# A change to a kernel

A Trainium2 kernel in raw Bass. Each change is traced through the code before it is run; then its result is given, and at the end why.

## The inputs

From the reference program:

~~~python
D_MODEL = 1024
BATCH = 1
SEQ = 2048
DEPTH = 1
DEC_BATCH = 1
DEC_SEQ = 64
PAST_LEN = 1024
CHUNK = 64
D_CONV = 1024
CONV_W = 31
N_HEADS = 16
N_KV_HEADS = 4
HEAD_DIM = 64
GROUP = N_HEADS // N_KV_HEADS
D_ATTN = N_HEADS * HEAD_DIM
IDX_HEADS = 8
IDX_DIM = 64
TOPK_MAX = 256
N_BUCKETS = 32
MAX_DIST = 128
Q_BLOCK = 128
EPS = 1e-6
SPLITS = (2 * D_CONV, D_CONV, D_ATTN, N_KV_HEADS * HEAD_DIM, N_KV_HEADS * HEAD_DIM, D_ATTN,
          IDX_HEADS * IDX_DIM, IDX_DIM, IDX_HEADS, 2 * D_MODEL)
D_IN = 2 * D_CONV + D_CONV + 2 * D_ATTN + 2 * N_KV_HEADS * HEAD_DIM + IDX_HEADS * IDX_DIM + IDX_DIM + IDX_HEADS + 2 * D_MODEL
kernel_name = 'hybrid_conformer_dsa_stream_step'
_drawn_inputs = setup_inputs
def setup_inputs(seed: int = 0) -> dict:
    key = jax.random.key(seed)
    ks = jax.random.split(key, 22)
    def n(k, shape, s):
        return jax.random.normal(k, shape, jnp.float32) * s
    return {
        'x_prompt': n(ks[0], (BATCH, SEQ, D_MODEL), 1.0),
        'x_sample': n(ks[1], (DEC_BATCH, DEC_SEQ, D_MODEL), 1.0),
        'c_prompt': n(ks[2], (BATCH, D_MODEL), 1.0),
        'c_sample': n(ks[3], (DEC_BATCH, D_MODEL), 1.0),
        'cache_k': n(ks[4], (DEPTH, DEC_BATCH, PAST_LEN, N_KV_HEADS, HEAD_DIM), 1.0),
        'cache_v': n(ks[5], (DEPTH, DEC_BATCH, PAST_LEN, N_KV_HEADS, HEAD_DIM), 1.0),
        'cache_kidx': n(ks[6], (DEPTH, DEC_BATCH, PAST_LEN, IDX_DIM), 1.0),
        'state_conv': n(ks[7], (DEPTH, DEC_BATCH, CONV_W - 1, D_CONV), 0.5),
        'rel_bias': n(ks[8], (N_BUCKETS, N_HEADS), 0.5),
        'ada_w': n(ks[9], (DEPTH, D_MODEL, 3 * D_MODEL), D_MODEL ** -0.5),
        'ada_b': n(ks[10], (DEPTH, 3 * D_MODEL), 0.02),
        'norm_pre': 1.0 + n(ks[11], (DEPTH, D_MODEL), 0.05),
        'norm_post': 1.0 + n(ks[12], (DEPTH, D_MODEL), 0.05),
        'w_in': n(ks[13], (DEPTH, D_MODEL, D_IN), D_MODEL ** -0.5),
        'conv_w': n(ks[14], (DEPTH, CONV_W, D_CONV), CONV_W ** -0.5),
        'conv_b': n(ks[15], (DEPTH, D_CONV), 0.02),
        'conv_ln_g': 1.0 + n(ks[16], (DEPTH, D_CONV), 0.05),
        'conv_ln_b': n(ks[17], (DEPTH, D_CONV), 0.02),
        'w_conv_out': n(ks[18], (DEPTH, D_CONV, D_MODEL), D_CONV ** -0.5),
        'w_attn_out': n(ks[19], (DEPTH, D_ATTN, D_MODEL), D_ATTN ** -0.5),
        'w_out': n(ks[20], (DEPTH, D_MODEL, D_MODEL), D_MODEL ** -0.5),
    }
def setup_inputs(seed=0):
    import zlib
    import numpy as np
    out = dict(_drawn_inputs(seed))
    spreads = {}
    factors = {'conv_b': 3.937, 'conv_ln_b': 5.993}
    for name, (base, spread) in spreads.items():
        noise = np.random.default_rng([zlib.crc32(name.encode()), seed]).standard_normal(out[name].shape)
        drawn = base * np.exp(spread * noise) if base else spread * noise
        out[name] = __import__('jax').numpy.asarray(drawn.astype(out[name].dtype))
    for name, factor in factors.items():
        out[name] = (out[name] * factor).astype(out[name].dtype)
    return out
~~~

## The kernel

This version passes the check below. Parts that the changes do not touch are left out, as marked.

~~~python
import math
from contextlib import ExitStack
import numpy as np
import concourse.bass as bass
from concourse import mybir
F32 = mybir.dt.float32
F32R = mybir.dt.float32r
BF16 = mybir.dt.bfloat16
F16 = mybir.dt.float16
I32 = mybir.dt.int32
ALU = mybir.AluOpType
ACT = mybir.ActivationFunctionType
AX = mybir.AxisListType
ds = bass.ds
P = 128
D = 1024
KC = D // P
SEQ, DEC, PAST = 2048, 64, 1024
T = SEQ + DEC
NT = SEQ // P
# ... lines 21 to 23 left out
HEADS, KV, HD = 16, 4, 64
GROUP = HEADS // KV
# ... lines 26 to 29 left out
KEYS = SEQ + PAST + DEC
SKEYS = PAST + DEC
# ... lines 32 to 39 left out
ROWW = 2 * KV * HD + HD + IH
UPAD = STATE + SEQ + STATE + DEC
YW = UPAD - STATE
NEAR = 2 * P
BROW = NEAR + P - 1
NEG = -1e30
LOWEST = -3.0e38
MASKPAD = 64
KPAD = KEYS + MASKPAD
W = T // 2
# ... lines 50 to 61 left out
    half = NB // 2
# ... lines 63 to 72 left out
class Memory:
    def __init__(self, nc, ctx):
        self.nc, self.ctx = nc, ctx
        sb = lambda n, s, d=F32: ctx.enter_context(nc.sbuf_tensor(n, s, d))
        self.ident = sb("ident", [P, P])
        self.mean_ones = sb("mean_ones", [P, P])
        self.fold = sb("fold", [P, HD])
        self.ones = sb("ones", [P, 1])
        self.vecs = sb("vecs", [P, KC, NROWS])
        self.mod = sb("mod", [P, 3, KC, 2])
        self.mod_a = sb("mod_a", [P, KC, 2])
        self.gate_g = sb("gate_g", [P, KC, 2])
        self.rstd = sb("rstd", [P, NT + 1])
        self.wi = sb("wi", [P, NT + 1, IH])
        self.psum = [ctx.enter_context(nc.psum_tensor(f"psum{i}", [P, 2048], F32)) for i in range(2)]
# ... lines 88 to 93 stand in the diff
        self.end = self.base + size - 64
    def bank(self, n):
        return self.psum[n // 4][:, (n % 4) * 512:(n % 4 + 1) * 512]
    def signals(self, ctx, prefix):
# ... lines 98 to 101 left out
        def sem(name):
            held.append(self.nc.alloc_semaphore(name=prefix + name))
            return held[-1]
        ctx.callback(clear)
        return sem
    def high(self, parts):
        return (self.end - sum((int(np.prod(shape[1:])) * mybir.dt.size(dt) + 63) // 64 * 64 for shape, dt in parts)) // 64 * 64
    def layout(self, name, parts, at=None):
        at, out = self.base if at is None else at, []
        self.at = {}
        for k, (shape, dt) in enumerate(parts):
            size = int(np.prod(shape[1:])) * mybir.dt.size(dt)
            self.at[f"{name}{k}"] = at
            out.append(self.nc.alloc_sbuf_tensor_at(f"{name}{k}", shape, dt, offset=at))
            at += (size + 63) // 64 * 64
        assert at <= self.end, (name, at - self.end)
        return out
def setup_stage(nc, mem, x, w, scr):
    with ExitStack() as ctx:
        sem = mem.signals(ctx, "setup_")
        NA, AB = 6, 3
        parts = mem.layout("su", [
# ... lines 124 to 129 left out
        kc, kic, kct, kict, onehot, relb, brow, silu_c, ss, newton, wraw, mrow = parts[4 + AB:]
        s_vec, s_cache, s_bias = sem("vec"), sem("cache"), sem("bias")
# ... lines 132 to 136 left out
        s_ct, s_cte, s_store, s_b, s_be = sem("ct"), sem("cte"), sem("store"), sem("b"), sem("be")
# ... lines 138 to 141 left out
        def _(sp):
# ... lines 143 to 166 left out
        def _(act):
# ... lines 168 to 187 left out
        def _(pool):
# ... lines 189 to 304 left out
def row_stage(nc, mem, x, w, out, scr, xall, whi, wlo):
    with ExitStack() as ctx:
        sem = lambda n: ctx.enter_context(nc.semaphore("row_" + n))
        parts = mem.layout("rw", [([P, NT + 1, D], F32), ([P, KC, ROWW], F32R), ([P, KC, ROWW], F32R)]
                           + [([P, KC, P], F32)] * 2 + [([P, KC, P], F32R)] * 4
                           + [([P, ROWW], F32)] * 2 + [([P, 3, P], F32)] * 2)
        h, stage, kt = parts[3:5], parts[9:11], parts[11:13]
        half_acts = [([P, KC, W], F32R)] * 2
        kept = mem.layout("ha", half_acts, at=mem.high(half_acts))
        assert mem.high(half_acts) >= mem.base + sum((int(np.prod(part.shape[1:])) * 4 + 63) // 64 * 64 for part in parts)
        KEEP = W // P
        early = mem.layout("eq", [([P, KC, P], F32R)] * 4 + [([P, KC, P], F32)] * 4)
# ... lines 317 to 332 left out
        HALF = ROWW // 2
        WI = KVW + HD
        NTL = NT + 1
        tr = mem.psum[0][:, 0:D]
        zs = [[mem.bank(2 + 2 * b + k)[:, 0:HALF] for k in range(2)] for b in range(2)]
# ... lines 338 to 344 left out
            def high(t):
                act.wait_ge(s_h, t + 1)
                if t == 0:
                    act.wait_ge(mem.s_bias, 16)
                    act.wait_ge(mem.s_cache, 48)
                if t >= KEEP + 2:
                    act.wait_ge(s_mm, t - 1)
                    act.wait_ge(s_hid[t % 2], 32 * ((t - KEEP) // 2))
                if t == KEEP + 2:
                    act.wait_ge(s_tail, 32)
                nc.scalar.copy(parts_of(t)[0], h[t % 2][:]).then_inc(s_hi, 1)
# ... lines 356 to 505 left out
    def __init__(self, sections):
        self.sections, self.first = sections, [0]
        for _, steps in sections:
            self.first.append(self.first[-1] + steps)
# ... lines 510 to 520 left out
    def __init__(self, nc, sem, raw, whi, wlo, psum, ones):
        self.ones = ones[:].unsqueeze(2).to_broadcast([P, KC, P])
        self.nc, self.raw, self.whi, self.wlo, self.psum = nc, raw, whi, wlo, psum
        self.s_raw = [sem("raw0"), sem("raw1")]
        self.s_hi, self.s_split, self.s_mm, self.s_read = sem("hi"), sem("split"), sem("mm"), sem("read")
    def load(self, engine, b, before, src):
        if is_later(before):
            engine.wait_ge(self.s_split, 2 * before + b - 1)
        engine.dma_start(self.raw[b][:], src).then_inc(self.s_raw[b], 16)
# ... lines 530 to 537 left out
    def product(self, pe, b, before, ahi, alo, ready=None):
# ... lines 539 to 550 left out
    def __init__(self, engine, sem, done=0):
        self.engine, self.sem, self.done = engine, sem, done
# ... lines 553 to 556 left out
class Search:
    SCALAR = (15, 12, 14, 11, NT, 4, 3)
    VECTOR = (13, 9, 7, 2, 6, 10, 8, 5)
    ROUNDS = 32
    def __init__(self):
        order = self.SCALAR + self.VECTOR
        self.column = {t: j for j, t in enumerate(order)}
        assert sorted(order) == list(range(2, NT + 1))
def part_of(scores, t):
    return scores[:, score_offset(t):score_offset(t) + keys_of(t)[1]]
def count_signs(nc, act, search, scores, r, junks, cells, s_cand, s_sign):
    act.wait_ge(s_cand, r + 1)
    done = len(search.SCALAR) * r
    for k, t in enumerate(search.SCALAR):
# ... lines 571 to 573 left out
        nc.scalar.activation(junks[(done + k) % 2][:, 0:keys_of(t)[1]], part_of(scores, t), ACT.Sign,
                             bias=cells["candidate"][:, j:j + 1].bitcast(F32), scale=-1.0, accum_out=cells["count"][:, j:j + 1]).then_inc(s_sign, 1)
def select_keys(nc, dve, search, s_chain, s_cand, s_sign, scores, masks, cells, junk, equal, rank):
# ... lines 577 to 587 left out
    def reach(tiles, threshold, compare=ALU.is_lt):
        done = chain.done
# ... lines 590 to 615 left out
    plain, low, next_low, high, carry = (limbs[:, k, :] for k in range(5))
# ... lines 617 to 651 left out
def gate_stage(nc, mem, w, scr, kept, early):
    total = score_offset(NT) + SKEYS
    search = Search()
    with ExitStack() as ctx:
        sem = mem.signals(ctx, "gate_")
        ntk = NT - 1
        parts = mem.layout("gt", [([P, total], F32)] + [([P, W], F32)] * 4 + [([P, KC, P], F32)] * 2 + [([P, KC, P], F32R)] * 4)
# ... lines 659 to 662 left out
        at = mem.at["gt10"] + 4 * KC * P
        ki, *rest = mem.layout("gs", [([P, KEYS], F32R)] + [([P, QB, P], F32R)] * 4, at=at)
        qhi, qlo = rest[0:2], rest[2:4]
        ki_raw = nc.alloc_sbuf_tensor_at("gs_raw", [P, KEYS], F32, offset=at + KIW)
        assert at + 2 * KIW <= mem.high([([P, KC, W], F32R)] * 2)
        late = mem.layout("gl", [([P, W], F32)] + [([P, SEQ], BF16)] * 3 + [([P, SEQ], F16)]
                          + [([P, ntk], F32)] * 3 + [([P, ntk], I32)] * 4 + [([P, 1], I32), ([P, 5, ntk], I32)], at=at)
        ustage, junk, equal, junk2, rank = late[0:5]
        cells = {"count": late[5], "goal": late[6], "short": late[7], "value": late[8],
# ... lines 672 to 677 stand in the diff
        qi_hi = [nc.alloc_sbuf_tensor_at(f"gq_hi{b}", [P, W], F32R, offset=mem.base + (4 * total + 63) // 64 * 64 + 4 * W * b) for b in range(2)]
        qi_lo = [nc.alloc_sbuf_tensor_at(f"gq_lo{b}", [P, W], F32R, offset=mem.base + (4 * total + 63) // 64 * 64 + 4 * W * (2 + b)) for b in range(2)]
        relu = stage[2:4]
        UW, YH = STATE + SEQ + STATE + DEC - W, SEQ + STATE + DEC - W
        (masks, *conv) = mem.layout("cv", [([P, total + MASKPAD], BF16)] + [([P, UW], F32)] * 4 + [([P, YH], F32)] * 4)
# ... lines 683 to 687 left out
        s_second, s_ki, s_kis, s_qhi = sem("second"), sem("ki"), sem("kis"), sem("qhi")
        s_early, s_wfirst = sem("early"), [sem("wfirst0"), sem("wfirst1")]
# ... lines 690 to 696 left out
        s_qst, s_q = [sem("qst0"), sem("qst1")], [sem("q0"), sem("q1")]
        s_dot, s_relu, s_acc = sem("dot"), sem("relu"), sem("acc")
        s_chunk, s_wst, s_wld = sem("chunk"), [sem("wst0"), sem("wst1")], [sem("wld0"), sem("wld1")]
        s_store = [sem("store0"), sem("store1")]
# ... lines 701 to 708 left out
        QI, FRONT, E = 8, 6, 2
        order = ([("gm", i) for i in range(FRONT // 2)] + [("u", i) for i in range(KC)] + [("gm", i) for i in range(FRONT // 2, KC)]
                 + [(kind, i) for kind in ("gc", "ga", "q") for i in range(KC // 2)])
        pairs = [(half, kind, i) for half in range(2) for kind, i in order]
        half_pairs = len(order)
        BLOCKS = 2 * half_pairs
        PAIR0 = (QI - E) // 2
# ... lines 716 to 721 stand in the diff
            width = keys_of(t)[1]
            n = -(-width // 1024)
            return [(k * (width // n), width // n) for k in range(n)]
        dots_after = [0]
        for t, g in units:
# ... lines 727 to 753 left out
        def _(sp):
            def load(n):
                b = n % 2
                if n >= E + 4:
                    sp.wait_ge(pr.s_split, n - E - 1)
                if n >= QI + 2:
                    keep(n - QI - 2)
                if n < QI + BLOCKS:
                    sp.dma_start(raw[b][:], weights(n)).then_inc(pr.s_raw[b], 16)
# ... lines 763 to 780 left out
            def queries(k):
                t, g = units[k]
                n = P if t < NT else DEC
                if k == 0:
                    sp.wait_ge(s_kis, 2)
                for b in range(2):
                    sp.wait_ge(s_qst[b], 64 if (t + 1) * P <= W else 128)
                if k >= 2:
                    sp.wait_ge(s_dot, dots_after[k - 1])
                for part, name in ((qhi, "qih"), (qlo, "qil")):
                    for half in range(2):
                        sp.dma_start(part[k % 2][half * HD:(half + 1) * HD, :, 0:n].bitcast(F32),
                                     scr[name].rearrange("(h d) t -> d h t", d=HD)[:, QB * g:QB * (g + 1), t * P:t * P + n]).then_inc(s_q[k % 2], 16)
# ... lines 794 to 812 left out
            def conv_load(k):
                half, c = k // 4, 2 * (k % 4)
                for c, e in ((c, 2 * (k % 2)), (c + 1, 2 * (k % 2) + 1)):
# ... lines 816 to 818 left out
                    else:
                        sp.dma_start(u[e][:, 0:STATE + SEQ - W], rows[:, W - STATE:SEQ]).then_inc(s_uload[k % 2], 16)
                        sp.dma_start(u[e][:, UW - DEC:UW], rows[:, SEQ:T]).then_inc(s_uload[k % 2], 16)
# ... lines 822 to 831 left out
            for k in range(8):
                if k + 1 == 4:
                    sp.wait_ge(s_ustore, 16 * 2 * KC)
                if k:
# ... lines 836 to 841 stand in the diff
        @block.gpsimd
        def _(pool):
            def store(m):
                half, _, i = pairs[m]
# ... lines 846 to 877 left out
        def _(pe):
# ... lines 879 to 909 left out
            for k, (t, g) in enumerate(units):
                key0, width = keys_of(t)
                pe.wait_ge(s_q[k % 2], 64 * (k // 2 + 1))
                for h in range(QB):
                    for o, w_ in pieces_of(t):
                        if count >= 2:
                            pe.wait_ge(s_relu, count - 1)
                        for at, m in widths(0, w_):
                            keys = ki[:, key0 + o + at:key0 + o + at + m]
# ... lines 919 to 1058 left out
        def _(dve):
# ... lines 1060 to 1099 left out
            for k in range(8):
# ... lines 1101 to 1114 left out
                for k_ in range(CONV_W):
                    for e, (c, mine, to) in enumerate(both):
# ... lines 1117 to 1122 left out
                            ins = nc.vector.scalar_tensor_tensor(to[:, 0:width], mine[:, k_:k_ + width], tap, to[:, 0:width], ALU.mult, ALU.add)
                        ins.then_inc(s_tap, 1)
                        if step in gated_at:
# ... lines 1126 to 1132 stand in the diff
    RING = 3
    TILES = [t for k in range(NT // 2) for t in (k, NT - 1 - k)] + [NT]
    def __init__(self):
        self.units = [(g, t) for g in range(KV) for t in self.TILES]
        self.blocks = [-(-keys_of(t)[1] // P) for _, t in self.units]
        self.first, self.pairs = [], []
# ... lines 1139 to 1164 left out
        self.end = len(self.pairs) + self.LAG + 4
        self.steps = range(self.begin, self.end)
        self.chunks_at = {s: [x[1:] for x in placed if x[0] == s] for s in self.steps}
        done = [max(x[0] for x in placed if x[1] == u) for u in range(len(self.units))]
        at = lambda when: {s: [u for u, w in enumerate(when) if w == s] for s in self.steps}
# ... lines 1170 to 1189 left out
    def queries(self, u):
        return P if self.units[u][1] < NT else DEC
    def near(self, u):
# ... lines 1193 to 1197 left out
    def chunks(self, u):
        width = keys_of(self.units[u][1])[1]
        last = self.near(u)[0]
        rest = width - last
        n = -(-rest // 512)
        size = 320 if self.units[u][1] == NT else 512
        out = [(k, min(size, rest - k)) for k in range(0, rest, size)]
        assert len(out) == n
# ... lines 1206 to 1212 stand in the diff
    NTL = NT + 1
    VB = (SEQ + PAST) // P + 1
    GW = GROUP * HD
    VW = HD + 1
# ... lines 1217 to 1249 stand in the diff
        s_q, s_ga, s_st = [sem("q0"), sem("q1")], [sem(f"ga{i}") for i in range(3)], [sem("st0"), sem("st1")]
# ... lines 1251 to 1261 stand in the diff
        def buffer_free(engine, u):
            if u >= 3:
                engine.wait_ge(s_S, plan.last[u - 3] + 1)
        @block.sync
        def _(sp):
            def group(g):
                cols = slice(g * HD, (g + 1) * HD)
                if g >= 1:
                    sp.wait_ge(s_ktmp, 4 * g)
                    sp.wait_ge(s_kst, g)
                if g >= 2:
                    end = NTL * (g - 1) - 1
# ... lines 1274 to 1290 stand in the diff
                if g:
                    heads = slice(g * GROUP, (g + 1) * GROUP)
                    sp.dma_start(bias[g % 2][:], scr["bias"][heads, P - 1:P - 1 + P * (BROW - 1)]
                                 .rearrange("h (q r) -> q h r", r=BROW - 1)[:, :, 0:NEAR]).then_inc(s_brow, 16)
                    bias_columns(g)
            def bias_columns(g):
                heads = slice(g * GROUP, (g + 1) * GROUP)
                for d in range(2):
                    at = NEAR - 1 - P * d
                    sp.dma_start(btl[g % 2][:, d, :].rearrange("p (h q) -> p h q", h=GROUP).bitcast(F32),
                                 scr["biasT"][heads, at:at + P * (BROW - 1)]
                                 .rearrange("h (k r) -> k h r", r=BROW - 1)[:, :, 0:P]).then_inc(s_b, 16)
            def queries(u):
                g, t = units[u]
                n = plan.queries(u)
                if u >= 2:
                    sp.wait_ge(s_query, 2 * (u - 1))
                for half in range(2):
                    sp.dma_start(qraw[u % 2][half * HD:(half + 1) * HD, 0:GROUP * n].rearrange("d (h t) -> d h t", h=GROUP),
                                 scr["q"][g * GW:(g + 1) * GW, t * P:t * P + n].rearrange("(h d) t -> d h t", d=HD)).then_inc(s_q[u % 2], 16)
            def gates(u):
# ... lines 1312 to 1315 left out
                sp.dma_start(ga[u % 3][:, :, 0:n],
                             scr["ga"][g * GW:(g + 1) * GW, t * P:t * P + n].rearrange("(c p) t -> p c t", p=P)).then_inc(s_ga[u % 3], 16)
            def store(u):
# ... lines 1319 to 1321 left out
                sp.dma_start(scr["a"][g * GW:(g + 1) * GW, t * P:t * P + n].rearrange("(c p) t -> p c t", p=P),
                             astage[u % 2][:, :, 0:n]).then_inc(s_st[u % 2], 16)
            for s in plan.steps:
# ... lines 1325 to 1331 stand in the diff
                for u in plan.gates_at[s]:
                    gates(u)
            for b in range(2):
# ... lines 1335 to 1384 stand in the diff
                nc.gpsimd.tensor_tensor(q2[u % 3][0:HD, :], qraw[u % 2][0:HD, :], qhi[u % 3][0:HD, :].bitcast(F32), ALU.subtract).then_inc(s_query, 1)
            def nears(u, piece=None):
                g, t = units[u]
                width, n, c0 = plan.near(u)
# ... lines 1389 to 1398 stand in the diff
                        pool.wait_ge(s_ring, plan.slot[("max",) + before + (len(plan.chunks(before[0])) - 1,)] + 1)
                    if width > n and h < 2:
                        nc.gpsimd.tensor_copy(near[e % 2][:, 0:width - n], masks[:, o:o + width - n])
                    nc.gpsimd.tensor_tensor(near[e % 2][:, width - n:width], bias[g % 2][:, h, c0:c0 + n],
# ... lines 1403 to 1415 stand in the diff
                u, mine = pairs[j]
                g, t = units[u]
                b = mine[k]
                n = GROUP * plan.queries(u)
                key0, width = keys_of(t)
                o = score_offset(t)
                keys = slice(key0 + b * P, key0 + (b + 1) * P)
                dst = st[j % 2][:, k, 0:n]
                if k == 0 and j >= 2:
# ... lines 1425 to 1430 stand in the diff
                nc.tensor.matmul(dst, k2[g % 2][0:VW, keys], q2[u % 3][0:VW, 0:n], start=False, stop=False)
                d = b - (plan.blocks[u] - 2)
                if d >= 0:
                    if u % NTL == 0:
                        pe.wait_ge(s_bias, 2 * g + 2)
# ... lines 1436 to 1442 left out
            def values(j, k):
# ... lines 1444 to 1455 left out
                end = b == plan.blocks[u] - 1
# ... lines 1457 to 1502 left out
                    last = nc.tensor.transpose(bank(("cols", u))[:, c * n:(c + 1) * n], orow[u % 2][0:n, c * P:(c + 1) * P], mem.ident[0:n, 0:n])
# ... lines 1504 to 1522 left out
                for u in plan.cols_at[s]:
                    columns(u)
# ... lines 1525 to 1538 stand in the diff
                if j is not None:
                    u, mine = pairs[j]
                    n = GROUP * plan.queries(u)
# ... lines 1542 to 1546 left out
                    nc.scalar.activation(phi[j % 3][:, 0:len(mine), 0:n], src, ACT.Exp).then_inc(s_phi, 1)
                for u in plan.shift_at[s]:
# ... lines 1549 to 1552 left out
                    nc.scalar.copy(q2[u % 3][HD:VW, 0:n], bank(("shift", u))[HD:VW, 0:n]).then_inc(s_aux, 1)
                for u in plan.copy_at[s]:
# ... lines 1555 to 1558 left out
                    nc.scalar.copy(accs[u % 2][:, 0:n], acc[0:VW, 0:n]).then_inc(s_acc, 1)
        @block.vector
        def _(dve):
            nc.vector.memset(masks[:, total:total + MASKPAD], NEG).then_inc(s_set, 1)
            nc.vector.tensor_copy(ident_r[:], mem.ident[:]).then_inc(s_set, 1)
# ... lines 1564 to 1582 stand in the diff
                k, w = plan.chunks(u)[c]
                o = score_offset(t) + k
                r = plan.slot[("max", u, h, c)]
                e = GROUP * u + h
                if c == len(plan.chunks(u)) - 1:
                    dve.wait_ge(s_near, e + 1)
# ... lines 1589 to 1596 left out
                nc.vector.tensor_tensor_reduce(out=junk[r % 2][:, 0:w], in0=bank(("max", u, h, c))[:, 0:w], in1=other, scale=1.0, scalar=LOWEST,
                                               op0=ALU.add, op1=ALU.max, accum_out=mx[:, u % 2, h, c:c + 1]).then_inc(s_ring, 1)
# ... lines 1599 to 1623 left out
                nc.vector.tensor_tensor(astage[u % 2][:, :, 0:n], bank(("cols", u))[:, 0:2 * n].rearrange("p (c q) -> p c q", c=2),
                                        ga[u % 3][:, :, 0:n], ALU.mult).then_inc(s_gate, 1)
# ... lines 1626 to 1643 left out
def branch_stage(nc, mem, x, w, out, scr):
# ... lines 1645 to 1648 left out
    BLOCKS = [(r, k, k % 2) for r in range(len(runs)) for k in range(KC)]
    HALVES = 2 * KC
    with ExitStack() as ctx:
        sem = lambda n: ctx.enter_context(nc.semaphore("br_" + n))
        parts = mem.layout("br", [([P, KC, W], F32R)] * 4 + [([P, KC, P], F32)] * 2 + [([P, KC, P], F32R)] * 4
# ... lines 1654 to 1669 left out
        s_first = [sem(f"first{c}") for c in range(KC)]
        s_fhi, s_flo = sem("fhi"), sem("flo")
        s_second, s_acts, s_merged = sem("second"), sem("acts"), sem("merged")
        s_gate, s_old, s_store = [sem("gate0"), sem("gate1")], [sem("old0"), sem("old1")], [sem("store0"), sem("store1")]
# ... lines 1674 to 1754 left out
            def high(q):
                half, at = q // NCH, cols(q)
                act.wait_ge(s_out, q + 1)
                nc.scalar.copy(acts[half][0][:, :, at], y[half][:, :, at]).then_inc(s_nhi, 1)
# ... lines 1759 to 1966 left out
def output_stage(nc, mem, x, out, scr, ready):
    with ExitStack() as ctx:
        sem = lambda n: ctx.enter_context(nc.semaphore("out_" + n))
        whi, wlo, gain, mhi0, mlo0, xt0 = ready
        parts = mem.layout("ou", [([P, KC, P], F32R)] * 2 + [([P, D], F32)] * 3 + [([P, 2], F32)] * 4, at=mem.base + 2 * KC * W * 4)
# ... lines 1972 to 1975 left out
        s_m, s_x, s_store = [sem("m0"), sem("m1")], [sem("x0"), sem("x1")], [sem("store0"), sem("store1")]
# ... lines 1977 to 1997 left out
        def _(sp):
            sp.wait_ge(mem.s_last, 32)
            def load(t, b, before):
                n = DEC if sample(t) else P
                if is_later(before):
                    sp.wait_ge(s_mm, t - 1)
                if b or is_later(before):
                    sp.dma_start(mlo[b][:, :, 0:n].bitcast(F32),
                                 scr["m2"].rearrange("(c p) t -> p c t", p=P)[:, :, ds(t * P, n)]).then_inc(s_m[b], 16)
                if is_later(before):
                    sp.wait_ge(s_y, t - 1)
                src = x["x_sample"][0] if sample(t) else x["x_prompt"][0, ds(t * P, P), :]
                if b or is_later(before):
                    sp.dma_start(xt[b][0:n, :], src).then_inc(s_x[b], 16)
            tiles(sp, load)
        @block.scalar
        def _(act):
            nc.scalar.preload_act_table(ACT.Sqrt)
            def high(t, b, before):
                act.wait_ge(s_m[b], 16 * (before + b))
                nc.scalar.copy(mhi[b][:], mlo[b][:].bitcast(F32)).then_inc(s_hi, 1)
# ... lines 2019 to 2027 left out
        def _(dve):
            def low(t, b, before):
# ... lines 2030 to 2057 left out
        def _(pe):
# ... lines 2059 to 2071 left out
        def _(pool):
            def store(t, b, before):
                pool.wait_ge(s_y, t + 1)
                dst, n = (out["y_sample"], DEC) if sample(t) else (out["y_prompt"][ds(t * P, P), :], P)
                pool.dma_start(dst, yt[b][0:n, :]).then_inc(s_store[b], 16)
            tiles(pool, store)
            pool.wait_ge(s_store[0], 16 * (NT // 2 + 1))
            pool.wait_ge(s_store[1], 16 * (NT // 2))
def build(nc, x, w, out, scr, upto=99, probe=None):
    with ExitStack() as ctx:
        mem = Memory(nc, ctx)
        xall, whi, wlo = setup_stage(nc, mem, x, w, scr)
# ... lines 2084 to 2094 stand in the diff
            output_stage(nc, mem, x, out, scr, ready)
SCRATCH = {"k": (KV * HD, KEYS), "ki": (HD, KEYS), "bias": (HEADS, P * BROW), "biasT": (HEADS, P * BROW + NEAR), "hhi": (P, KC, T), "hlo": (P, KC, T),
           "qih": (IH * HD, T), "qil": (IH * HD, T), "q": (D, T), "u": (D, T), "y": (D, YW), "gm": (2 * D, T), "gc": (D, T), "ga": (D, T),
           "a": (D, T), "m": (D, T), "m2": (D, T), "ws": (56, 2, P, KC * P), "rows": (HEADS, 2 * BROW)}
# ... lines 2099 to 2115 left out
    for name, shape, _ in OUTPUTS:
# ... lines 2117 to 2122 left out
~~~

## The check

Each version is built for the chip and then run in the instruction-level simulator with its race detector on. The run must end, and the outputs must be finite and agree with the reference within bounds. A version can fail by a data race, a semaphore race, a deadlock, NaN or inf, wrong values, a read of memory that it has not written, or a refusal by the build. The simulator fills memory that was never written with NaN and refuses most reads of bytes that still belong to an earlier tile.

## Change 1, to the kernel above

~~~diff
--- before.py
+++ after.py
@@ -88,6 +88,10 @@
         self.s_bias = nc.alloc_semaphore(name="bias_rows")
         self.s_cache = nc.alloc_semaphore(name="cache_rows")
         self.s_last = nc.alloc_semaphore(name="last_merged")
+        self.s_front = nc.alloc_semaphore(name="front_keys")
+        self.s_keys = nc.alloc_semaphore(name="first_keys")
+        self.s_near = nc.alloc_semaphore(name="first_bias")
+        self.s_first = [nc.alloc_semaphore(name=f"first_queries{u}") for u in range(2)]
         self.base = (nc.sbuf_base + 63) // 64 * 64
         size = nc.sbuf_usable_end - self.base - 64
         ctx.enter_context(nc.sbuf_tensor("arena", [P, size // 4 - 16], F32))
@@ -672,6 +676,9 @@
                  "candidate": late[9], "taken": late[10], "flip": late[11], "bit": late[12], "limbs": late[13]}
         assert mem.at["gl13"] + 20 * ntk <= mem.high([([P, KC, W], F32R)] * 2)
         junks = (junk2, rank)
+        ustage_end = mem.at["gl1"]
+        first = FirstGroup(nc, mem)
+        assert first.at >= ustage_end
         ahi, alo = kept
         early_hi, early_lo, early_raw = early
         second = mem.layout("gb", [([P, KC, W], F32R)] * 2)
@@ -716,6 +723,7 @@
         u_done = [sum(1 for p in pairs[:m] if p[1] == "u") for m in range(len(pairs) + 1)]
         o_done = [m - u_done[m] for m in range(len(pairs) + 1)]
         TAPS = 2 * (CONV_W + 1)
+        FETCH_AT = 6
         tiles = list(range(2, NT + 1))
         units = [(t, g) for t in tiles for g in range(IH // QB)]
         def pieces_of(t):
@@ -836,6 +844,13 @@
                     conv_store(k - 1)
                 if k + 1 < 8:
                     conv_load(k + 1)
+                if k == FETCH_AT:
+                    sp.wait_ge(mem.s_bias, 48)
+                    first.load(sp, scr)
+            for unit, done in ((0, o_done[half_pairs]), (1, o_done[len(pairs) - KC // 2 + 1])):
+                for b in range(2):
+                    sp.wait_ge(s_store[b], 16 * done)
+                first.queries(sp, scr, unit)
             conv_store(7)
             for b in range(2):
                 sp.wait_ge(s_ystore[b], 16 * KC)
@@ -1126,7 +1141,30 @@
                             gated(gated_at[step])
                         step += 1
                 dve.wait_ge(s_tap, base + TAPS)
-    return masks
+    return masks, first
+class FirstGroup:
+    FRONT = KPAD // 2
+    def __init__(self, nc, mem):
+        self.nc, self.mem = nc, mem
+        end = mem.high([([P, KC, W], F32R)] * 2)
+        after = (end + 4 * (KPAD - KEYS) - 4 * KPAD) // 64 * 64
+        self.at = after - 4 * GROUP * P * 2 - 4 * GROUP * NEAR
+        self.end = after + 4 * KPAD
+        assert after + 4 * KEYS <= end
+        *self.qraw, self.bias, self.keys = mem.layout("fg", [([P, GROUP * P], F32)] * 2 + [([P, GROUP, NEAR], F32), ([P, KPAD], F32R)], at=self.at)
+    def queries(self, sp, scr, u):
+        t = AttentionPlan.TILES[u]
+        for half in range(2):
+            sp.dma_start(self.qraw[u][half * HD:(half + 1) * HD, :].rearrange("d (h t) -> d h t", h=GROUP),
+                         scr["q"][0:GROUP * HD, t * P:(t + 1) * P].rearrange("(h d) t -> d h t", d=HD)).then_inc(self.mem.s_first[u], 16)
+    def load(self, sp, scr):
+        mem, cut, bias, keys = self.mem, self.FRONT, self.bias, self.keys
+        for half in range(2):
+            sp.dma_start(keys[half * HD:(half + 1) * HD, 0:cut].bitcast(F32), scr["k"][0:HD, 0:cut]).then_inc(mem.s_front, 16)
+        sp.dma_start(bias[:], scr["bias"][0:GROUP, P - 1:P - 1 + P * (BROW - 1)]
+                     .rearrange("h (q r) -> q h r", r=BROW - 1)[:, :, 0:NEAR]).then_inc(mem.s_near, 16)
+        for half in range(2):
+            sp.dma_start(keys[half * HD:(half + 1) * HD, cut:KEYS].bitcast(F32), scr["k"][0:HD, cut:KEYS]).then_inc(mem.s_keys, 16)
 class AttentionPlan:
     LAG = 2
     MOST = 4
@@ -1206,7 +1244,7 @@
         return out + [(rest, last)]
     def pair(self, s):
         return s if 0 <= s < len(self.pairs) else None
-def attention_stage(nc, mem, x, out, scr, masks):
+def attention_stage(nc, mem, x, out, scr, masks, first):
     total = score_offset(NT) + SKEYS
     plan = AttentionPlan()
     units, pairs = plan.units, plan.pairs
@@ -1217,33 +1255,25 @@
     Q4 = GROUP * P
     with ExitStack() as ctx:
         sem = lambda n: ctx.enter_context(nc.semaphore("att_" + n))
-        parts = mem.layout("at", [([P, total + MASKPAD], BF16)]
-                           + [([P, KPAD], F32R)] * 4
-                           + [([P, VB, 2, VW], F32R)] * 2
-                           + [([P, VB, HD], F32)]
-                           + [([P, GROUP, NEAR], F32)] * 2
-                           + [([P, 2, Q4], F32R)] * 4
-                           + [([P, Q4], F32)] * 2
-                           + [([P, Q4], F32R)] * 6
-                           + [([P, 2, 512], F32)] * 3
-                           + [([P, 2, 512], F32R)] * 3
-                           + [([P, 512], F32)] * 2 + [([P, 512], BF16)] * 2
-                           + [([VW, Q4], F32)] * 2 + [([P, GW], F32)] * 2
-                           + [([P, 2, P], F32)] * 5
-                           + [([P, GROUP, VW], F32R)] * 2
-                           + [([P, Q4], BF16), ([P, P], F32R)]
-                           + [([P, 2, GROUP, 4], F32), ([P, 2, GROUP], F32)])
-        masks_, kst, k2, vst, vraw = parts[0], parts[1:3], parts[3:5], parts[5:7], parts[7]
-        bias, bth, btl = parts[8:10], parts[10:12], parts[12:14]
-        qraw, qhi, q2 = parts[14:16], parts[16:19], parts[19:22]
-        prob, phi = parts[22:25], parts[25:28]
-        near, junk = parts[28:30], parts[30:32]
-        accs, orow = parts[32:34], parts[34:36]
-        ga, astage = parts[36:39], parts[39:41]
-        zs, ident4, ident_r = parts[41:43], parts[43], parts[44]
-        mx, rinv = parts[45:47]
-        plo = [nc.alloc_sbuf_tensor_at(f"at_plo{i}", [P, 2, 512], F32R, offset=mem.at[f"at{22 + i}"]) for i in range(3)]
-        ktmp = nc.alloc_sbuf_tensor_at("at_ktmp", [P, KPAD // 2], F32R, offset=mem.at["at7"])
+        before = mem.layout("at", [([P, total + MASKPAD], BF16)] + [([P, KPAD], F32R)] * 3 + [([P, VB, 2, VW], F32R)] * 2
+                            + [([P, VB, HD], F32), ([P, GROUP, NEAR], F32), ([P, 2, Q4], F32R)]
+                            + [([P, GW], F32)] * 2 + [([P, GROUP, VW], F32R)] + [([P, 2, GROUP, 4], F32), ([P, 2, GROUP], F32)])
+        ktmp = nc.alloc_sbuf_tensor_at("at_ktmp", [P, KPAD // 2], F32R, offset=mem.at["at6"])
+        assert mem.at["at13"] + 8 * GROUP <= first.at
+        (_, kst1, *k2), vst, vraw, bias1, bth0, orow, zs0, (mx, rinv) = (before[0:4], before[4:6], before[6], before[7], before[8], before[9:11],
+                                                                    before[11], before[12:14])
+        qraw, bias0, kst0 = first.qraw, first.bias, first.keys
+        rest = mem.layout("az", [([P, 2, 512], F32)] * 3 + [([P, 2, 512], F32R)] * 3
+                          + [([P, 2, Q4], F32R)] * 3 + [([P, Q4], F32R)] * 6
+                          + [([P, 512], F32)] * 2 + [([P, 512], BF16)] * 2 + [([VW, Q4], F32)] * 2
+                          + [([P, 2, P], F32)] * 5 + [([P, GROUP, VW], F32R), ([P, Q4], BF16), ([P, P], F32R)],
+                          at=(first.end + 63) // 64 * 64)
+        prob, phi, (bth1, *btl) = rest[0:3], rest[3:6], rest[6:9]
+        qhi, q2, near, junk, accs = rest[9:12], rest[12:15], rest[15:17], rest[17:19], rest[19:21]
+        ga, astage, zs1, ident4, ident_r = rest[21:24], rest[24:26], rest[26], rest[27], rest[28]
+        kst, bias, bth, zs = [kst0, kst1], [bias0, bias1], [bth0, bth1], [zs0, zs1]
+        plo = [nc.alloc_sbuf_tensor_at(f"at_plo{i}", [P, 2, 512], F32R, offset=mem.at[f"az{i}"]) for i in range(3)]
+        ktmp0 = nc.alloc_sbuf_tensor_at("at_ktmp0", [P, KPAD], F32R, offset=mem.at["az0"])
         st = [mem.psum[0][:, k * 1024:(k + 1) * 1024].rearrange("p (b n) -> p b n", b=2) for k in range(2)]
         acc, ring = mem.bank(4), [mem.bank(5 + k) for k in range(plan.RING)]
         s_v, s_k, s_b = sem("v"), sem("k"), sem("b")
@@ -1251,11 +1281,10 @@
         s_set, s_vst, s_ktmp, s_kst, s_bias, s_query, s_near = (sem(n) for n in ("set", "vst", "ktmp", "kst", "bias", "query", "near"))
         s_rp, s_ring, s_S, s_phi, s_plo, s_pv = (sem(n) for n in ("rp", "ring", "S", "phi", "plo", "pv"))
         s_neg, s_zp, s_aux, s_acc, s_ri, s_gate = (sem(n) for n in ("neg", "zp", "aux", "acc", "ri", "gate"))
-        POOL_SET, DVE_SET = 4, 5
+        POOL_SET, DVE_SET = 4, 4
         low = slice(HD, P)
-        s_k2, s_pad, s_front, s_brow, s_fhi = (sem(n) for n in ("k2", "pad", "front", "brow", "fhi"))
-        FRONT = KPAD // 2
-        ktmp0 = nc.alloc_sbuf_tensor_at("at_ktmp0", [P, KPAD], F32R, offset=mem.at["at22"])
+        s_k2, s_pad, s_brow, s_fhi = (sem(n) for n in ("k2", "pad", "brow", "fhi"))
+        FRONT = first.FRONT
         block = ctx.enter_context(nc.Block())
         def bank(key):
             return ring[plan.turn[key] % plan.RING]
@@ -1274,17 +1303,10 @@
                     sp.wait_ge(s_S, plan.last[end] + 1)
                     sp.wait_ge(s_near, GROUP * (end + 1))
                 if g == 0:
-                    sp.dma_start(kst[0][0:HD, 0:FRONT].bitcast(F32), scr["k"][0:HD, 0:FRONT]).then_inc(s_front, 16)
-                    sp.dma_start(kst[0][low, 0:FRONT].bitcast(F32), scr["k"][0:HD, 0:FRONT]).then_inc(s_front, 16)
-                    queries(0)
-                    sp.wait_ge(mem.s_bias, 48)
-                    sp.dma_start(bias[0][:], scr["bias"][0:GROUP, P - 1:P - 1 + P * (BROW - 1)]
-                                 .rearrange("h (q r) -> q h r", r=BROW - 1)[:, :, 0:NEAR]).then_inc(s_brow, 16)
-                for half in range(2):
-                    cut = slice(0 if g else FRONT, KEYS)
-                    sp.dma_start(kst[g % 2][half * HD:(half + 1) * HD, cut].bitcast(F32), scr["k"][g * HD:(g + 1) * HD, cut]).then_inc(s_k, 16)
-                if g == 0:
                     bias_columns(0)
+                else:
+                    for half in range(2):
+                        sp.dma_start(kst[g % 2][half * HD:(half + 1) * HD, 0:KEYS].bitcast(F32), scr["k"][g * HD:(g + 1) * HD, 0:KEYS]).then_inc(s_k, 16)
                 sp.dma_start(vraw[:, 0:NT, :], out["v_prompt"].rearrange("(i p) d -> p i d", p=P)[:, :, cols]).then_inc(s_v, 16)
                 sp.dma_start(vraw[:, NT:VB - 1, :], x["cache_v"][0, 0].rearrange("(i p) g d -> p i (g d)", p=P)[:, :, cols]).then_inc(s_v, 16)
                 sp.dma_start(vraw[0:DEC, VB - 1, :], out["v_sample"][:, cols]).then_inc(s_v, 16)
@@ -1325,7 +1347,7 @@
                 if s in plan.group_at:
                     group(plan.group_at[s])
                 for u in plan.queries_at[s]:
-                    if u:
+                    if u >= 2:
                         queries(u)
                 for u in plan.store_at[s]:
                     store(u)
@@ -1335,50 +1357,65 @@
                 sp.wait_ge(s_st[b], 16 * (len(units) // 2))
         @block.gpsimd
         def _(pool):
+            nc.gpsimd.memset(vraw[DEC:P, VB - 1, :], 0.0).then_inc(s_vst, 1)
+            pool.wait_ge(s_vst, 1)
             for b in range(2):
                 nc.gpsimd.memset(zs[b][:].bitcast(F32), 0.0).then_inc(s_set, 1)
                 nc.gpsimd.memset(vst[b][:].rearrange("p v s d -> p (v s) d")[:, :, HD:VW].bitcast(F32), 0.0).then_inc(s_set, 1)
-            def group_values(g):
+            def so_far(g, k):
+                pool.wait_ge(s_near, GROUP * (NTL * (g - 1) + k) + 2)
+            def values_high(g, k):
                 b = g % 2
-                pool.wait_ge(s_near, GROUP * (NTL * (g - 1) + 8) + 2 if g else GROUP)
-                if g == 0:
-                    pool.wait_ge(s_bias, 2)
+                so_far(g, k)
                 nc.gpsimd.memset(vraw[DEC:P, VB - 1, :], 0.0).then_inc(s_vst, 1)
                 pool.wait_ge(s_vst, 3 * g + 1)
                 pool.wait_ge(s_v, 48 * (g + 1))
                 if g >= 2:
                     pool.wait_ge(s_pv, plan.last[NTL * (g - 1) - 1] + 1)
                 nc.gpsimd.tensor_copy(vst[b][:, :, 0, 0:HD], vraw[:]).then_inc(s_vst, 1)
-                if g < 2:
+                if g == 1:
                     nc.gpsimd.memset(vst[b][:, :, 0, HD:VW].bitcast(F32), 1.0)
+                pool.wait_ge(s_vst, 3 * g + 2)
+            def values_low(g, k=None):
+                b = g % 2
+                if g:
+                    so_far(g, k)
                 pool.wait_ge(s_vst, 3 * g + 2)
                 nc.gpsimd.tensor_tensor(vst[b][:, :, 1, 0:HD], vraw[:], vst[b][:, :, 0, 0:HD].bitcast(F32), ALU.subtract).then_inc(s_vst, 1)
                 pool.wait_ge(s_vst, 3 * g + 3)
-            def group_keys(g, c):
+            def keys_high(g, k, c):
                 b = g % 2
-                pool.wait_ge(s_near, GROUP * (NTL * (g - 1) + 9 + c) + 2)
+                so_far(g, k)
                 if c == 0:
-                    pool.wait_ge(s_k, 32 * (g + 1))
+                    pool.wait_ge(s_k, 32 * g)
+                if g == 1 and c == 0:
+                    nc.gpsimd.memset(k2[1][HD:VW, :].bitcast(F32), 1.0).then_inc(s_set, 1)
+                    pool.wait_ge(s_set, POOL_SET + DVE_SET + 1)
                 cols = slice(c * (KPAD // 2), (c + 1) * (KPAD // 2))
                 nc.gpsimd.tensor_copy(k2[b][0:HD, cols], kst[b][0:HD, cols].bitcast(F32))
                 nc.gpsimd.tensor_copy(ktmp[low, :], kst[b][low, cols].bitcast(F32)).then_inc(s_ktmp, 1)
                 pool.wait_ge(s_ktmp, 4 * g + 2 * c + 1)
+            def keys_low(g, k, c):
+                b = g % 2
+                so_far(g, k)
+                cols = slice(c * (KPAD // 2), (c + 1) * (KPAD // 2))
                 nc.gpsimd.tensor_tensor(kst[b][low, cols], kst[b][low, cols].bitcast(F32), ktmp[low, :].bitcast(F32), ALU.subtract).then_inc(s_ktmp, 1)
                 pool.wait_ge(s_ktmp, 4 * g + 2 * c + 2)
-            def group_high(g):
+            def group_high(g, k):
                 b = g % 2
-                pool.wait_ge(s_near, GROUP * (NTL * (g - 1) + 11) + 2)
+                so_far(g, k)
                 pool.wait_ge(s_ktmp, 4 * g + 4)
                 nc.gpsimd.tensor_copy(kst[b][0:HD, :], kst[b][0:HD, :].bitcast(F32)).then_inc(s_kst, 1)
                 pool.wait_ge(s_kst, g + 1)
-            def group_bias(g):
+            def bias_high(g):
+                pool.wait_ge(s_b, 32 * (g + 1))
+                nc.gpsimd.tensor_copy(bth[g % 2][:], btl[g % 2][:].bitcast(F32)).then_inc(s_bias, 1)
+            def bias_low(g):
                 b = g % 2
-                pool.wait_ge(s_b, 32 * (g + 1))
-                nc.gpsimd.tensor_copy(bth[b][:], btl[b][:].bitcast(F32)).then_inc(s_bias, 1)
                 pool.wait_ge(s_bias, 2 * g + 1)
                 nc.gpsimd.tensor_tensor(btl[b][:], btl[b][:].bitcast(F32), bth[b][:].bitcast(F32), ALU.subtract).then_inc(s_bias, 1)
             def queries(u):
-                pool.wait_ge(s_q[u % 2], 32 * (u // 2 + 1))
+                pool.wait_ge(mem.s_first[u] if u < 2 else s_q[u % 2], 32 * max(u // 2, 1))
                 buffer_free(pool, u)
                 nc.gpsimd.tensor_copy(qhi[u % 3][:], qraw[u % 2][:]).then_inc(s_query, 1)
                 pool.wait_ge(s_query, 2 * u + 1)
@@ -1389,10 +1426,10 @@
                 o = score_offset(t) + keys_of(t)[1] - width
                 last = len(plan.chunks(u)) - 1
                 if u % NTL == 0:
-                    pool.wait_ge(s_brow, 16 * (g + 1))
+                    pool.wait_ge(s_brow if g else mem.s_near, 16 * max(g, 1))
                 for h in range(GROUP):
                     if h == 2 and piece:
-                        piece(u // NTL + 1)
+                        piece(u // NTL + 1, u % NTL)
                     e = GROUP * u + h
                     if e >= 2:
                         before = (u, h - 2) if h >= 2 else (u - 1, h + 2)
@@ -1403,13 +1440,18 @@
                                             masks[:, o + width - n:o + width], ALU.add).then_inc(s_near, 1)
             queries(0)
             nears(0)
-            group_bias(0)
-            group_values(0)
-            parts_of_group = {8: group_values, 9: lambda g: group_keys(g, 0), 10: lambda g: group_keys(g, 1), 11: group_high, 12: group_bias}
-            for u in range(len(units)):
-                if u:
-                    queries(u)
-                    nears(u, parts_of_group.get(u % NTL) if u // NTL + 1 < KV else None)
+            pool.wait_ge(s_set, POOL_SET + DVE_SET)
+            nc.gpsimd.memset(vst[0][:, :, 0, HD:VW].bitcast(F32), 1.0)
+            bias_low(0)
+            queries(1)
+            values_low(0)
+            nears(1)
+            parts_of_group = {6: values_high, 7: values_low, 8: lambda g, k: keys_high(g, k, 0), 9: lambda g, k: keys_low(g, k, 0),
+                              10: lambda g, k: keys_high(g, k, 1), 11: lambda g, k: keys_low(g, k, 1), 12: group_high,
+                              13: lambda g, k: (bias_high(g), bias_low(g))}
+            for u in range(2, len(units)):
+                queries(u)
+                nears(u, parts_of_group.get(u % NTL) if u // NTL + 1 < KV else None)
         @block.tensor
         def _(pe):
             def scores(j, k):
@@ -1425,6 +1467,8 @@
                     pe.wait_ge(s_phi, j - 1)
                 if j == 0 and k == 0:
                     pe.wait_ge(s_k2, 1)
+                if u == NTL:
+                    pe.wait_ge(s_set, POOL_SET + DVE_SET + 1)
                 nc.tensor.matmul(dst, kst[g % 2][:, keys], qhi[u % 3][:, 0:n], start=True, stop=False)
                 if j == plan.first[u] and k == 0:
                     pe.wait_ge(s_aux, u + 1)
@@ -1525,14 +1569,19 @@
         @block.scalar
         def _(act):
             nc.scalar.preload_act_table(ACT.Exp)
-            act.wait_ge(s_front, 32)
+            act.wait_ge(mem.s_front, 32)
             nc.scalar.copy(kst[0][0:HD, 0:FRONT], kst[0][0:HD, 0:FRONT].bitcast(F32)).then_inc(s_fhi, 1)
-            act.wait_ge(s_k, 32)
+            act.wait_ge(mem.s_keys, 32)
             nc.scalar.copy(kst[0][0:HD, FRONT:KEYS], kst[0][0:HD, FRONT:KEYS].bitcast(F32)).then_inc(s_kst, 1)
             act.wait_ge(s_fhi, 1)
             act.wait_ge(s_kst, 1)
             act.wait_ge(s_pad, 1)
             nc.scalar.copy(k2[0][0:HD, :], kst[0][0:HD, :].bitcast(F32)).then_inc(s_k2, 1)
+            act.wait_ge(s_b, 32)
+            nc.scalar.copy(bth[0][:], btl[0][:].bitcast(F32)).then_inc(s_bias, 1)
+            act.wait_ge(s_v, 48)
+            act.wait_ge(s_vst, 1)
+            nc.scalar.copy(vst[0][:, :, 0, 0:HD], vraw[:]).then_inc(s_vst, 1)
             act.wait_ge(s_set, POOL_SET + DVE_SET)
             for s in plan.steps:
                 j = plan.pair(s)
@@ -1564,19 +1613,19 @@
             nc.vector.tensor_copy(ident4[:].rearrange("p (h q) -> p h q", h=GROUP), mem.ident[:].unsqueeze(1).to_broadcast([P, GROUP, P])).then_inc(s_set, 1)
             for b in range(2):
                 nc.vector.memset(kst[b][:, KEYS:KPAD].bitcast(F32), 0.0).then_inc(s_pad, 1)
-            nc.vector.memset(k2[0][HD:VW, :].bitcast(F32), 1.0).then_inc(s_set, 1)
             half = FRONT
             for c in range(2):
                 cols = slice(c * half, (c + 1) * half)
+                if c:
+                    nc.vector.memset(k2[0][HD:VW, :].bitcast(F32), 1.0).then_inc(s_set, 1)
                 if c == 0:
-                    dve.wait_ge(s_front, 32)
+                    dve.wait_ge(mem.s_front, 32)
                 else:
                     dve.wait_ge(s_pad, 2)
-                    dve.wait_ge(s_k, 32)
+                    dve.wait_ge(mem.s_keys, 32)
                 nc.vector.tensor_copy(ktmp0[low, cols], kst[0][low, cols].bitcast(F32)).then_inc(s_ktmp, 1)
                 dve.wait_ge(s_ktmp, 2 * c + 1)
                 nc.vector.tensor_tensor(kst[0][low, cols], kst[0][low, cols].bitcast(F32), ktmp0[low, cols].bitcast(F32), ALU.subtract).then_inc(s_ktmp, 1)
-            nc.vector.memset(k2[1][HD:VW, :].bitcast(F32), 1.0).then_inc(s_set, 1)
             dve.wait_ge(s_set, POOL_SET + DVE_SET)
             def largest(u, h, c):
                 g, t = units[u]
@@ -2084,11 +2133,11 @@
         if upto >= 2:
             kept, early = row_stage(nc, mem, x, w, out, scr, xall, whi, wlo)
         if upto >= 4:
-            masks = gate_stage(nc, mem, w, scr, kept, early)
+            masks, first = gate_stage(nc, mem, w, scr, kept, early)
             if probe and upto == 4:
                 probe(nc, masks)
         if upto >= 6:
-            attention_stage(nc, mem, x, out, scr, masks)
+            attention_stage(nc, mem, x, out, scr, masks, first)
         if upto >= 7:
             ready = branch_stage(nc, mem, x, w, out, scr)
         if upto >= 8:
~~~

### Trace

1. Hunks in order.
- Memory: new semaphores `s_front`, `s_keys`, `s_near`, `s_first[0..1]`.
- gate_stage: `FirstGroup` built, `first.at >= ustage_end` asserted, `FETCH_AT = 6`.
- gate SP loop: `first.load` at k = 6; after the loop, waits on `s_store[b]`, then `first.queries` for units 0 and 1.
- `FirstGroup`: layout "fg" (two `qraw`, `bias`, `keys`).
- attention layout: split into "at" and "az" around "fg"; `ktmp`, `plo`, `ktmp0` get new offsets.
- `DVE_SET` 5 to 4; local `s_front` removed.
- attention SP: group-0 key, query and bias loads removed; `queries(u)` from u = 2.
- Pool: leading `vraw` memset; pieces split over k = 6..13; `k2[1]` ones memset moved from DVE; new prologue order.
- PE: wait on `s_set` 9 at `u == NTL`.
- ACT: waits on `mem.*`; takes the `bth[0]` and `vst[0]` high copies.
- DVE: `k2[0]` memset moves into c = 1.
- build: passes `first`.

2. Placement of "fg". KEYS = 3136, KPAD = 3200, W = 1056. With `end` the start of the kept halves, `after` = end + 256 − 12800 = end − 12544, a multiple of 64. `first.at` = after − 4096 − 4096 = end − 20736. `keys` columns 0:KEYS finish exactly at `end`; the 256-byte pad overlaps `kept` but is first written by the DVE memset in the attention block. That overlap closes.

3. Does "fg" overlap the gate stage's "gl" buffers? `total` = 128·136 + 1088 = 18496, assuming `keys_of(t)` is (t+1)·128 wide. "gt" takes 73984 + 16896 + 8192 + 16384 = 115456, so `at` = base + 115456. `ustage` ends at 119680; `junk`, `equal`, `junk2`, `rank` end at 136064; the cells reach about 136896.
The "gs" assert needs at + 25088 ≤ end if KIW = 4·KEYS, so end ≥ base + 140544 and the arena is at least 208128 bytes. The Trainium skill's "SBUF — State Buffer" gives about 208 KiB usable (212992), from which the `Memory` tensors and margins come off, over 1.6 KiB plus `vecs`. So end ≤ about base + 143700 and `first.at` lies between base + 119808 and about base + 123000. The assert against 119680 holds. "fg" therefore covers `equal`, `junk2`, `rank`, the cells and part of `junk`.

4. Are those buffers dead at k = 6? They are used by `select_keys` on DVE and `count_signs` on ACT. In the DVE block the conv loop `for k in range(8)` comes last, and `masks` is laid out together with the conv buffers. `first.load` follows `conv_store(5)`, which must wait for DVE conv work. That wait and the call of `select_keys` are in lines left out. Only `ustage` is protected by the assert, which fits a buffer still live during the conv loop. No printed line shows a live reader.

5. `first.load` sources. `scr["k"]` comes from earlier blocks; `sp.wait_ge(mem.s_bias, 48)` moves along with the bias read. Two DMAs each on `s_front` and `s_keys`, waited at the full 32; one on `s_near`, waited at 16.

6. Is the `s_store` count reachable, and does it cover `scr["q"]`? `order` has 3 + 8 + 5 + 12 = 28 entries, so 56 pairs, 16 of kind "u". `o_done[28]` = 20. `len(pairs) − 4 + 1` = 53, so `o_done[53]` = 37, of a maximum of 40. Pair 52 is ("q", 0) of half 1, which 53 includes. TILES starts 0, 15: tile 0 lies in half 0, tile 15 (columns 1920:2048) in half 1. Rows 0:256 are pair ("q", 0) at two 128-row blocks per pair. The wait is 320 and 592 on each of `s_store[0]` and `s_store[1]`, reachable if each non-u pair posts 16 to both, as two semaphores and four `stage` buffers suggest. The body of `store(m)` is left out.
Could 592 be met by a later store? The Trainium skill's "DMA: Bandwidth & Descriptors" warns that two DMAs in flight on one semaphore can fill each other's count. Stores 38 to 40 follow on `s_store[b]`; whether each issues only after the previous one has landed depends on the unseen reuse waits. This stays open.

7. These DMAs finish after the gate block's last printed waits (`s_ystore`). Their consumers wait in the next block: Pool on `mem.s_first[u]` at 32·max(0,1) = 32, ACT and DVE on `mem.s_front` and `mem.s_keys`. The semaphores belong to `Memory`, not to `signals`, like `mem.s_last`, so no clear touches them.

8. Attention space. "at": masks 37120, three keys 38400, VB = 25 so `vst` 13000 → 13056 twice, `vraw` 6400, `bias1` 4096, `bth0` 4096, `orow` 2048, `zs0` 1040 → 1088, `mx` 128: "at13" = 119488, plus 32 = 119520 ≤ 119808.
"az": 24576 + 12288 + 12288 + 4096 + 2048 + 4096 + 5120 + 1088 + 1024 + 512 = 67136, from end + 256, against 67592 bytes rounded above `end`: 67392 fits. `ktmp` (6400) sits on `vraw` at "at6"; `ktmp0` (12800) at "az0" spills 512 bytes into `phi[0]`, as it did at "at22". Indices unpack correctly: 14 and 29 parts.

9. Shifted counts. `s_k`: group g ≥ 1 posts 32, wait 32·g. `s_brow`: 16·g. `s_q`: u = 2 waits 32, u = 4 waits 64; SP's `s_query` wait of 2(u−1) still frees `qraw`. `s_ktmp`: DVE gives 4; g = 1 waits 5, 6, 7, 8. `s_kst`: ACT 1, then g + 1.

10. `s_vst`. Pool memset 1, ACT copy 2 (after `s_v` 48 and `s_vst` 1), `values_low(0)` waits 2 and gives 3; `values_high(1)` gives 4 and 5, `values_low(1)` 6. The memset covers partitions 64:128 of block 24, disjoint from SP's three `vraw` DMAs. ACT's read of `vraw` is ordered before later writes through Pool's wait for 3.
The ones column of `vst[0]` now follows `wait_ge(s_set, 8)` and precedes `values_low(0)`, whose increment covers it as before.

11. `s_set`. Pool 4; DVE masks, `ident_r`, `ident4`, `k2[0]` = 4; total 8. The ninth increment comes at unit 8, long after every wait for 8 has passed on engines that fed `s_near`. Pool and PE wait for 9; `k2[1][HD:VW]` is first read at `u == NTL`. Partition 64 of `k2[0]` is disjoint from ACT's copy to 0:64, and DVE's own wait for 8 precedes everything that leads to `s_aux`.

12. Deadlock in the prologue? ACT waits on `s_b` 32 and `s_v` 48, both plain SP loads in `group(0)`. Pool's `bias_low(0)` waits for `s_bias` 1 from ACT, which up to there needs nothing from Pool. `queries(1)` likewise, and `values_low(0)` needs only the first memset from Pool. `so_far(g, k)` at h = 2 asks for 4u + 2, exactly Pool's count. No cycle appears.

13. Do group loads arrive for the earlier pieces? `values_high` now runs at k = 6, not 8, and waits for `s_v` 48(g+1). SP issues `group(g)` at `plan.group_at`, which is left out; its waits (`s_ktmp` 4g, `s_kst` g, unit NTL(g−1)−1) are all met before the group's first units. If that step came after stores depending on unit 6 or later, SP and Pool would block each other; `group_at` decides.
`ktmp` overwrites `vraw` at k = 8, after `values_low` waited at k = 7. SP's next `vraw` load waits `s_ktmp` 4g. `bth[g%2]` at k = 13 is written after Pool's `buffer_free` wait on `s_S` has passed the older group.

14. Weighing. Every printed count agrees, the space sums fit by about 200 to 300 bytes, and the moved operands are SBUF copies legal on ACT and Pool. Open points rest on unseen lines: the "gl" overlap at k = 6, the 592 wait, and `group_at`. The riskiest new access is `first.load` writing over `junk2`, `rank` and the cells, closed by its place after `conv_store(k - 1)` under `if k == FETCH_AT`. The forecast is a pass, with a race as the likeliest alternative.

Verdict before the run: it passes the check (chance of passing: 62 in 100).

### Result

The version passed the check. It also gave the right result on a Trainium2 chip.

## Why change 1 passed

A near version read memory that it had not written, or went out of bounds:

~~~text
RuntimeError: Attempt to read data for sbuf tensor ax0_10398 (id: 126) accessed memory that's potentially conflicting with
  - fg0_2734 (line 119, 
~~~

From that version to this one (the hunks that bear on the fault; 3 others are left out):

~~~diff
--- before.py
+++ after.py
@@ -843,8 +846,10 @@
                     conv_load(k + 1)
                 if k == FETCH_AT:
-                    for b in range(2):
-                        sp.wait_ge(s_store[b], 16 * o_done[-1])
                     sp.wait_ge(mem.s_bias, 48)
-                    FirstGroup(nc, mem).load(sp, scr)
+                    first.load(sp, scr)
+            for unit, done in ((0, o_done[half_pairs]), (1, o_done[len(pairs) - KC // 2 + 1])):
+                for b in range(2):
+                    sp.wait_ge(s_store[b], 16 * done)
+                first.queries(sp, scr, unit)
             conv_store(7)
             for b in range(2):
@@ -1137,5 +1142,5 @@
                         step += 1
                 dve.wait_ge(s_tap, base + TAPS)
-    return masks
+    return masks, first
 class FirstGroup:
     FRONT = KPAD // 2
@@ -1147,17 +1152,14 @@
         self.end = after + 4 * KPAD
         assert after + 4 * KEYS <= end
-    def tensors(self, prefix):
-        qraw0, qraw1, bias, keys = self.mem.layout(prefix, [([P, GROUP * P], F32)] * 2 + [([P, GROUP, NEAR], F32), ([P, KPAD], F32R)], at=self.at)
-        return [qraw0, qraw1], bias, keys
+        *self.qraw, self.bias, self.keys = mem.layout("fg", [([P, GROUP * P], F32)] * 2 + [([P, GROUP, NEAR], F32), ([P, KPAD], F32R)], at=self.at)
+    def queries(self, sp, scr, u):
+        t = AttentionPlan.TILES[u]
+        for half in range(2):
+            sp.dma_start(self.qraw[u][half * HD:(half + 1) * HD, :].rearrange("d (h t) -> d h t", h=GROUP),
+                         scr["q"][0:GROUP * HD, t * P:(t + 1) * P].rearrange("(h d) t -> d h t", d=HD)).then_inc(self.mem.s_first[u], 16)
     def load(self, sp, scr):
-        qraw, bias, keys = self.tensors("fg")
-        mem, cut = self.mem, self.FRONT
+        mem, cut, bias, keys = self.mem, self.FRONT, self.bias, self.keys
         for half in range(2):
             sp.dma_start(keys[half * HD:(half + 1) * HD, 0:cut].bitcast(F32), scr["k"][0:HD, 0:cut]).then_inc(mem.s_front, 16)
-        for u in range(2):
-            t = AttentionPlan.TILES[u]
-            for half in range(2):
-                sp.dma_start(qraw[u][half * HD:(half + 1) * HD, :].rearrange("d (h t) -> d h t", h=GROUP),
-                             scr["q"][0:GROUP * HD, t * P:(t + 1) * P].rearrange("(h d) t -> d h t", d=HD)).then_inc(mem.s_first[u], 16)
         sp.dma_start(bias[:], scr["bias"][0:GROUP, P - 1:P - 1 + P * (BROW - 1)]
                      .rearrange("h (q r) -> q h r", r=BROW - 1)[:, :, 0:NEAR]).then_inc(mem.s_near, 16)
@@ -1262,5 +1263,5 @@
         (_, kst1, *k2), vst, vraw, bias1, bth0, orow, zs0, (mx, rinv) = (before[0:4], before[4:6], before[6], before[7], before[8], before[9:11],
                                                                     before[11], before[12:14])
-        qraw, bias0, kst0 = first.tensors("ax")
+        qraw, bias0, kst0 = first.qraw, first.bias, first.keys
         rest = mem.layout("az", [([P, 2, 512], F32)] * 3 + [([P, 2, 512], F32R)] * 3
                           + [([P, 2, Q4], F32R)] * 3 + [([P, Q4], F32R)] * 6
@@ -2133,9 +2134,9 @@
             kept, early = row_stage(nc, mem, x, w, out, scr, xall, whi, wlo)
         if upto >= 4:
-            masks = gate_stage(nc, mem, w, scr, kept, early)
+            masks, first = gate_stage(nc, mem, w, scr, kept, early)
             if probe and upto == 4:
                 probe(nc, masks)
         if upto >= 6:
-            attention_stage(nc, mem, x, out, scr, masks)
+            attention_stage(nc, mem, x, out, scr, masks, first)
         if upto >= 7:
             ready = branch_stage(nc, mem, x, w, out, scr)
~~~

The change loads group 0's keys, bias and first two query tiles in `gate_stage` and reads them in `attention_stage`. The weak point is which tensor owns those bytes. The deciding rule comes from the check and the message: the simulator refuses most reads of bytes that still belong to another tensor.

The near version laid out the same offset twice. `FirstGroup(nc, mem).load` wrote through `self.tensors("fg")`, and attention read through `first.tensors("ax")`. Part 0 of each layout is `qraw0`, hence `ax0_10398` against `fg0_2734`. The read is likely GpSimd's `tensor_copy(qhi[u % 3][:], qraw[u % 2][:])` in `queries(0)`. Both names cover the same addresses, so a chip would likely have read the loaded data (not run).

This version calls `mem.layout("fg", ...)` once, in `__init__`, and hands the object on with `return masks, first` and the call in `build`. The line `qraw, bias0, kst0 = first.qraw, first.bias, first.keys` makes reader and writer share one tensor. The waits on `mem.s_first[u]` (32), `mem.s_front` (32), `mem.s_keys` (32) and `mem.s_near` (16) order the reads after the loads. In the original kernel the attention stage loaded these buffers itself, under the names it read.

The trace in hindsight. The forecast was right. Steps 7 and 9 to 12 (waits and counts) carried it, but no step checked that reader and writer share the "fg" tensors, where the near version failed; step 1 only notes "passes `first`".

Step 8 is false in "67592 bytes": the two kept halves take 2 × 33792 = 67584, and 67392 still fits.

Steps 3, 4, 6, 7 and 13 rested on left-out lines or guesses (`keys_of`, KIW, `select_keys`, `store(m)`, the clears, `group_at`). The result settles the asserts, the reachability of 592 and `group_at`; the race detector reported nothing on the "gl" overlap or `s_store`. Step 7's "finish after" is unsupported: no printed line shows that these DMAs finish after `s_ystore`. Step 14 lists the "gl" overlap as open and then calls it closed by its place after `conv_store(k - 1)`, whose waits are left out.

To carry over. When a load is moved into an earlier stage and its buffer is placed by offset, check that the later stage reads through the tensor object that the DMA wrote, not through a second allocation at the same address. The simulator refuses most such reads.
